# A change to a kernel

A Trainium2 kernel in raw Bass. Each change is traced through the code before it is run; then its result is given, and at the end why.

## The inputs

From the reference program:

~~~python
D_MODEL = 1024
BATCH = 1
SEQ = 512
DEPTH = 2
N_EVEN = (DEPTH + 1) // 2
N_ODD = DEPTH // 2
NORM_EPS = 1e-6
F32 = jnp.float32
GLA_HEADS = 4
GLA_DK = D_MODEL // 16
GLA_DV = D_MODEL // 8
GLA_RANK = 16
GLA_TAU = 16.0
GLA_CHUNK = 64
GLA_SIZES = (GLA_HEADS * GLA_DK, GLA_HEADS * GLA_DK, GLA_HEADS * GLA_DV, GLA_HEADS * GLA_DV, GLA_RANK)
GLA_COLS = 2 * GLA_HEADS * GLA_DK + 2 * GLA_HEADS * GLA_DV + GLA_RANK
RWKV_HEADS = 8
RWKV_N = 64
RWKV_WIDTH = RWKV_HEADS * RWKV_N
RWKV_LORA_W = 64
RWKV_LORA_A = 64
RWKV_LORA_G = 128
RWKV_CHUNK = 16
RWKV_DECAY_SCALE = 0.6065306597126334
RWKV_GN_EPS = RWKV_N * 1e-5
RWKV_L2_EPS = 1e-12
RWKV_SIZES = (RWKV_WIDTH, RWKV_LORA_W, RWKV_WIDTH, RWKV_WIDTH, RWKV_LORA_A, RWKV_LORA_G)
RWKV_COLS = 3 * RWKV_WIDTH + RWKV_LORA_W + RWKV_LORA_A + RWKV_LORA_G
AB_COLS = GLA_COLS + RWKV_COLS
LRU_WIDTH = D_MODEL // 2
LRU_BLOCKS = 4
LRU_BLOCK = LRU_WIDTH // LRU_BLOCKS
LRU_C = 8.0
LRU_CONV = 4
MLSTM_HEADS = 4
MLSTM_CONV = 4
def setup_inputs(seed=0):
    out = dict(first_inputs(seed))
    for name, value in second_inputs(seed + 1).items():
        if name != "x":
            out[name + "_2"] = value
    return out
def setup_inputs(seed=0):
    import zlib
    import numpy as np
    out = dict(_drawn_inputs(seed))
    spreads = {}
    factors = {'mem_norm_g': 5.264,
     'gla_norm_g': 3.405,
     'rwkv_k_k': 8.0,
     'rwkv_k_a': 3.49,
     'rwkv_ln_g': 4.152,
     'rwkv_ln_b': 3.166,
     'lru_gate_b': 8.0,
     'mlstm_conv_b': 4.287,
     'mlstm_norm_g': 5.082,
     'norm_xattn_g': 8.0,
     'ffn_conv_b': 2.83,
     'b_ada_2': 2.948,
     'norm1_w_2': 5.186,
     'lam_q1_2': 5.978,
     'lam_k1_2': 5.108,
     'lam_k2_2': 4.812,
     'subln_w_2': 6.831,
     'norm2_w_2': 3.315,
     'b_router_2': 4.874,
     'b1_2': 8.0,
     'b2_2': 64.0,
     'normf_w_2': 7.65}
    for name, (base, spread) in spreads.items():
        noise = np.random.default_rng([zlib.crc32(name.encode()), seed]).standard_normal(out[name].shape)
        drawn = base * np.exp(spread * noise) if base else spread * noise
        out[name] = jnp.asarray(drawn.astype(out[name].dtype))
    for name, factor in factors.items():
        out[name] = (out[name] * factor).astype(out[name].dtype)
    return out
~~~

## The kernel

This version passes the check below. Parts that the changes do not touch are left out, as marked.

~~~python
from contextlib import ExitStack
import numpy as np
import concourse.bass as bass
from concourse import mybir
F32 = mybir.dt.float32
F32R = mybir.dt.float32r
I32 = mybir.dt.int32
U32 = mybir.dt.uint32
ALU = mybir.AluOpType
ACT = mybir.ActivationFunctionType
AX = mybir.AxisListType
P = 128
D = 1024
KB = D // P
T = 512
TT = T // P
# ... lines 17 to 24 left out
EPS = 1e-6
GN_EPS = 64 * 1e-5
# ... lines 27 to 43 left out
N_VEC = _at
MATS = ["ident", "ones", "blk64", "s16u", "s16l", "off16u", "s64u", "i64u", "causal_neg", "causal_neg_t", "rot",
        "before", "iota"]
N_CONST = len(MATS) * P + T
def constant_matrices():
# ... lines 49 to 60 left out
    restart = np.tile((np.arange(T) % 64 != 0).astype(np.float32), (P, 1))
# ... lines 62 to 73 left out
class Tally:
    def __init__(self, sem):
        self.sem, self.total = sem, 0
    def plan(self, n):
        base = self.total
        self.total += n
        return base
class Chain:
    def __init__(self, eng, sem):
        self.eng, self.sem, self.count, self.shift = eng, sem, 0, 0
    def link(self, ins):
# ... lines 85 to 94 left out
XN_AT = RING_AT + RING * KB * P
PROJ_AT = XN_AT + KB * T
MIX_AT = PROJ_AT + 28 * T
VEC_SB = MIX_AT + KB * T
CONST_AT = VEC_SB + 544
SMALL_AT = CONST_AT + N_CONST
# ... lines 101 to 103 left out
def program(nc, d, out):
    ctx = ExitStack()
    with ctx:
# ... lines 107 to 109 left out
        banks = ctx.enter_context(nc.psum_tensor("banks", [P, 8, 512], F32))
# ... lines 111 to 137 left out
        XN = region(XN_AT, KB, T)
        PROJ = region(PROJ_AT, 28, T)
        MIX = region(MIX_AT, KB, T)
        vecs = region(VEC_SB, N_VEC + 3)
        consts = region(CONST_AT, N_CONST)
        mat = {n: consts[:, i * P:(i + 1) * P] for i, n in enumerate(MATS)}
        restart = consts[:, len(MATS) * P:]
        small = region(SMALL_AT, 1536)
        def S(tile, n=1, at=0):
            return region(SCR_AT + tile * T + at, n, T)
        def vec(name, j=0, n=1):
            return vecs[:, VEC_AT[name] + j:VEC_AT[name] + j + n]
        eps = {v: vecs[:, N_VEC + n:N_VEC + n + 1] for n, v in enumerate((EPS, GN_EPS, L2_EPS))}
# ... lines 151 to 156 left out
        bank_free = Tally(sem("bank_free"))
# ... lines 158 to 165 left out
        pe_step = Tally(sem("pe_step"))
        dve_step = Tally(sem("dve_step"))
        act_step = Tally(sem("act_step"))
        out_stored = sem("out_stored")
        chain_sem = {"act": sem("act_order"), "dve": sem("dve_order")}
        link = {}
# ... lines 172 to 177 left out
        def need(eng, name):
            eng.wait_ge(*aux_sem[name])
        stages = []
        pool_work = []
        def flat(ap):
            return ap.rearrange("p a b -> p (a b)")
        PARTS = ((0, 0), (0, 1), (1, 0))
        chunk_split = split_tensor("chunk_split", SCR_AT + 8 * T, 2 * KB * P)
        def blocks_of(name, at, n=KB):
# ... lines 187 to 196 left out
        class Linear:
            def __init__(self, n_tiles, split, tokens=T, fresh=True, blocks=KB, banked=True):
                self.n, self.split, self.tokens, self.fresh = n_tiles, split, tokens, fresh
                self.c0 = chunks.plan(n_tiles)
                self.f0 = bank_free.plan(n_tiles if banked else 0)
                self.x0 = x_blocks.plan(blocks if fresh else 0)
# ... lines 203 to 206 left out
            def freed(self, j):
                return self.f0 + 4 + j + 1
# ... lines 209 to 214 left out
        def chunk_rest(dve, lin, j):
            n = lin.c0 + j
            dve.wait_ge(chunk_hi.sem, n + 1)
            at = (n % 2) * KB * P
            dve.tensor_tensor(chunk_split[:, 1, at:at + KB * P], flat(ring[:, n % RING]), chunk_split[:, 0, at:at + KB * P],
                              ALU.subtract).then_inc(chunk_taken.sem, 1)
# ... lines 221 to 226 left out
        def x_rest(dve, lin, k, x, gain=None):
            dve.wait_ge(x_hi.sem, lin.x0 + k + 1)
            hi, lo = (lin.split[part][k][:, 0:lin.tokens] for part in range(2))
            if gain is None:
                dve.tensor_tensor(lo, x, hi, ALU.subtract).then_inc(x_lo.sem, 1)
            else:
                dve.scalar_tensor_tensor(lo, x, gain, hi, ALU.mult, ALU.subtract).then_inc(x_lo.sem, 1)
        def tile_products(pe, lin, j):
            pe.wait_ge(bank_free.sem, lin.f0 + j + 1)
# ... lines 236 to 255 left out
        class RowRoots:
            def __init__(self, tokens, squares, roots, bank, by_token=None):
                self.tokens, self.squares, self.roots, self.bank, self.by_token = tokens, squares, roots, bank, by_token
                self.b_sq, self.b_added = sq_ready.plan(KB), squares_added.plan(1)
                self.b_sum, self.b_root = sum_ready.plan(1), root_ready.plan(1)
        def square(act, norm, k, x):
            act.activation(norm.squares[k][:, 0:norm.tokens], x, ACT.Square).then_inc(sq_ready.sem, 1)
# ... lines 263 to 281 left out
        def take_roots(act, norm):
            act.wait_ge(sum_ready.sem, norm.b_sum + 1)
            ins = act.activation(norm.roots, banks[:, norm.bank, 0:norm.tokens], ACT.Sqrt, bias=eps[EPS], scale=1.0 / D)
            if norm.by_token is not None:
                ins = act.activation(norm.by_token, banks[:, norm.bank + 1, 0:norm.tokens // P], ACT.Sqrt, bias=eps[EPS],
                                     scale=1.0 / D)
# ... lines 288 to 295 left out
        def linear(n_tiles, x, evac, place="scratch", fresh=True):
            lin = Linear(n_tiles, x_split[place], fresh=fresh)
            def pe(pe):
                for j in range(n_tiles):
                    tile_products(pe, lin, j)
            def act(act):
                for j in range(n_tiles):
                    chunk_high(act, lin, j)
                    if j == 0 and fresh:
                        for k in range(KB):
                            x_high(act, lin, k, x(k))
            def dve(dve):
                for j in range(n_tiles):
# ... lines 309 to 312 left out
                    if j:
                        dve.wait_ge(chunk_used.sem, lin.used(j - 1))
                        evac(dve, j - 1, lin.bank(j - 1)).then_inc(bank_free.sem, 1)
                dve.wait_ge(chunk_used.sem, lin.used(n_tiles - 1))
                evac(dve, n_tiles - 1, lin.bank(n_tiles - 1)).then_inc(bank_free.sem, 1)
            stages.append({"pe": pe, "act": act, "dve": dve})
        def row(buf, i, j):
            return buf[:, 4 * i + j, :]
# ... lines 321 to 340 stand in the diff
                    need(act, f"x{k // 2}")
                    x_high(act, values, k, x[k], gain[k])
                chunk_high(act, values, 1)
                for k in range(KB):
                    square(act, norm, k, x[k])
                    if k == 3:
# ... lines 347 to 356 stand in the diff
                    x_rest(dve, values, k, x[k], gain[k])
                chunk_rest(dve, values, 1)
                for k in range(KB):
                    add_square(dve, norm, k)
                    if k == 3:
                        chunk_rest(dve, values, 2)
                chunk_rest(dve, values, 3)
                chunk_rest(dve, rest, 0)
                invert_roots(dve, norm)
                dve.wait_ge(chunk_used.sem, values.used(3))
                for tt in range(TT):
                    dve.tensor_scalar(PROJ[:, 0:4, tt * P:(tt + 1) * P], banks[:, 4 + tt, :].rearrange("p (h c) -> p h c", c=P),
                                      norm.by_token[:, tt:tt + 1], None, ALU.mult)
                def out(j):
                    dst, bank = PROJ[:, 4 + j, :], rest.bank(j)
                    dve.wait_ge(chunk_used.sem, rest.used(j))
                    if j < FIRST_SHIFTED:
                        ins = dve.tensor_tensor(dst, bank, norm.roots, ALU.mult)
                    else:
                        y = turned[j % 2]
                        link["dve"](dve.tensor_tensor(y, bank, norm.roots, ALU.mult))
# ... lines 378 to 387 stand in the diff
        at_values = Tally(sem("attention_values"))
        def attention(layer):
            kT = flat(XN[:, 0:4, :]).rearrange("p (k t) -> p k t", k=KB)
            v_tok = flat(XN[:, 4:8, :]).rearrange("p (t c) -> p t c", t=2)
            q = PROJ[:, 0:8, :]
            prob = [flat(S(2 * h, 2)).rearrange("p (t k) -> p t k", t=TT) for h in range(4)]
            probT = [S(16 + 2 * h, 2) for h in range(4)]
            low, total = S(34)[:, 0, 0:16], S(34)[:, 0, 16:32]
            scale = 256 ** -0.5
            mem, mem_gain = [PROJ[:, k // 2, M * (k % 2):M * (k % 2) + M] for k in range(KB)], [vec("mem_g", k) for k in range(KB)]
# ... lines 398 to 414 left out
            def pe(pe):
                def scores(h):
                    pe.wait_ge(bank_free.sem, queries.freed(2 * h + 1))
                    if h >= 2:
                        pe.wait_ge(at_exp.sem, exps_done + h - 1)
                    for tt in range(TT):
                        for kk in range(2):
                            mm = pe.matmul(score_bank(h, tt), q[:, 2 * h + kk, tt * P:(tt + 1) * P], kT[:, 2 * h + kk, :],
                                           start=kk == 0, stop=kk == 1)
                    mm.then_inc(at_scored.sem, 1)
# ... lines 425 to 457 left out
                pe.wait_ge(bank_free.sem, queries.freed(5))
                for c in range(8):
                    if c == 4:
                        pe.wait_ge(bank_free.sem, queries.freed(7))
# ... lines 462 to 470 left out
            def act(act):
                def exponential(h):
                    act.wait_ge(at_low.sem, lows + h + 1)
                    for tt in range(TT):
                        ins = act.activation(prob[h][:, tt, :], score_bank(h, tt), ACT.Exp,
                                             bias=low[:, 4 * h + tt:4 * h + tt + 1], scale=scale,
# ... lines 477 to 670 left out
        class LastInput:
            def __init__(self, h_base):
# ... lines 673 to 788 left out
        def layer_end(layer, after=None):
# ... lines 790 to 818 left out
                aux("bias", (h_ready.sem, h_base + KB), [(flat(S(25, 4)), d["bias"])])
# ... lines 820 to 823 left out
            def pe(pe):
# ... lines 825 to 853 left out
                if after:
                    beside = mixer.pe(pe, next_lin.freed)
# ... lines 856 to 866 left out
            def act(act):
# ... lines 868 to 910 left out
                if after:
                    beside = mixer.act(act, next_lin.freed)
# ... lines 913 to 926 left out
            def dve(dve):
# ... lines 928 to 1006 left out
                beside = mixer.dve(dve, next_lin.freed)
# ... lines 1008 to 1022 left out
        def norm(src, dst, gain, tokens=T, scratch=None, needs=None, shift=None):
            sq = scratch if scratch is not None else S(0, KB)
            tts = tokens // P
            spread, roots = sq[:, 1, 0:tokens], sq[:, 2, 0:tts]
# ... lines 1027 to 1029 left out
            def act(act):
                if needs:
                    need(act, needs)
                for k in range(KB):
                    act.activation(sq[:, k, 0:tokens], src[:, k, 0:tokens], ACT.Square).then_inc(sq_ready.sem, 1)
                for work in early["act"]:
                    work(act)
                act.wait_ge(sum_ready.sem, b_sum + 1)
                act.activation(roots, banks[:, 6, 0:tts], ACT.Sqrt, bias=eps[EPS], scale=1.0 / D)\
                    .then_inc(root_ready.sem, 1)
            def pe(pe):
                pe.wait_ge(squares_added.sem, b_added + 1)
                for tt in range(tts):
                    mm = pe.matmul(banks[:, 6, tt:tt + 1], sq[:, 0, tt * P:(tt + 1) * P], mat["ones"][:, 0:1],
                                   start=True, stop=True)
                mm.then_inc(sum_ready.sem, 1)
                pe.wait_ge(spread_ready.sem, b_spread + 1)
                for tt in range(tts):
                    mm = pe.transpose(banks[:, 7, tt * P:(tt + 1) * P], spread[:, tt * P:(tt + 1) * P], mat["ident"])
                mm.then_inc(rstd_turned.sem, 1)
# ... lines 1050 to 1072 left out
        def head_norm(o, dst, gain, gate=None, scale=1.0):
            sq, rstd, y, spread, roots = S(8, 4), S(12, 4), S(16, 4), S(0, 4), S(24)[:, 0, 0:4 * TT]
            b_sq, b_sum, b_root = sq_ready.plan(4), sum_ready.plan(4), root_ready.plan(4)
            b_spread, b_turned, b_out = spread_ready.plan(4), rstd_turned.plan(4), rstd_out.plan(4)
            def act(act):
                for h in range(4):
                    act.activation(sq[:, h, :], o(h), ACT.Square).then_inc(sq_ready.sem, 1)
                for h in range(4):
                    act.wait_ge(sum_ready.sem, b_sum + h + 1)
                    act.activation(roots[:, TT * h:TT * (h + 1)], banks[:, h, 0:TT], ACT.Sqrt, bias=eps[EPS], scale=1.0 / P)\
                        .then_inc(root_ready.sem, 1)
                for h in range(4):
                    act.wait_ge(rstd_turned.sem, b_turned + h + 1)
                    act.copy(rstd[:, h, :], banks[:, h, :]).then_inc(rstd_out.sem, 1)
# ... lines 1087 to 1098 left out
            def dve(dve):
                L = link["dve"]
                for h in range(4):
                    hs = roots[:, TT * h:TT * (h + 1)]
                    dve.wait_ge(root_ready.sem, b_root + h + 1)
                    L(dve.reciprocal(hs, hs))
                    dve.tensor_copy(spread[:, h, :].rearrange("p (t c) -> p t c", c=P),
                                    hs.unsqueeze(2).to_broadcast([P, TT, P])).then_inc(spread_ready.sem, 1)
                for h in range(4):
                    dve.wait_ge(rstd_out.sem, b_out + h + 1)
                    g = gain(h) if gain else scale
                    last = y[:, h, :] if gate else dst[:, h, :]
                    ins = dve.scalar_tensor_tensor(last, o(h), g, rstd[:, h, :], ALU.mult, ALU.mult)
                    if gate:
# ... lines 1113 to 1227 stand in the diff
                for c in range(4):
                    at = 8 * tt + 2 * c
                    mm = pe.matmul(banks[:, bank, at:at + 2], sq[:, c, tt * P:(tt + 1) * P], halves, start=True, stop=True)
            return mm
        def turn_spread(pe, spread, bank):
            for c in range(4):
                for tt in range(TT):
                    mm = pe.transpose(banks[:, bank + c, tt * P:(tt + 1) * P], spread[:, tt, c * P:(c + 1) * P], mat["ident"])
# ... lines 1236 to 1239 left out
        def rwkv_prepare():
            r, k, v, wa, gl = PROJ[:, 13:17, :], PROJ[:, 17:21, :], PROJ[:, 21:25, :], PROJ[:, 25, :], PROJ[:, 26, :]
            gate, bonus = RW["gate"], RW["bonus"]
            sig, G, b, kk, t = S(0, 4), S(4, 4), S(8, 4), S(12, 4), S(28, 4)
            spread, roots = S(24, 4), S(33)[:, 0, 0:32]
            a_dec, b_inv, k_inv, end = RW["a_dec"], RW["b_inv"], RW["k_inv"], MIX[:, 4:8, :]
            p0, v0, a0 = pe_step.plan(8), dve_step.plan(12), act_step.plan(8)
# ... lines 1247 to 1253 left out
            def pe(pe):
                pe.wait_ge(act_step.sem, a0 + 1)
# ... lines 1256 to 1259 left out
                pe.wait_ge(act_step.sem, a0 + 4)
# ... lines 1261 to 1265 left out
                turn_spread(pe, spread, 4).then_inc(pe_step.sem, 1)
# ... lines 1267 to 1274 left out
                for n in range(2):
                    pe.wait_ge(dve_step.sem, v0 + 9 + n)
                    if n == 0:
                        pe.wait_ge(act_step.sem, a0 + 8)
                    transposes(pe, 0 + 4 * n, end if n == 0 else RW["k_end_t"]).then_inc(pe_step.sem, 1)
            def act(act):
                L = link["act"]
                act.activation(wa[0:64, :], wa[0:64, :], ACT.Tanh).then_inc(act_step.sem, 1)
                act.activation(gl, gl, ACT.Sigmoid).then_inc(act_step.sem, 1)
                act.wait_ge(dve_step.sem, v0 + 1)
                act.activation(flat(t), flat(kk), ACT.Square).then_inc(act_step.sem, 1)
# ... lines 1286 to 1290 left out
                ins.then_inc(act_step.sem, 1)
                act.wait_ge(pe_step.sem, p0 + 2)
                act.activation(roots, banks[:, 4, 0:32], ACT.Sqrt, bias=eps[L2_EPS]).then_inc(act_step.sem, 1)
# ... lines 1294 to 1296 left out
                act.activation(flat(RW["e_inv"]), flat(G), ACT.Exp, scale=DECAY).then_inc(act_step.sem, 1)
                act.activation(flat(RW["e_end"]), flat(RW["e_end"]), ACT.Exp, scale=-DECAY).then_inc(act_step.sem, 1)
# ... lines 1299 to 1301 left out
                ins.then_inc(act_step.sem, 1)
            def dve(dve):
                L = link["dve"]
                step = dve_step.sem
                for c in range(4):
                    ins = dve.tensor_scalar(kk[:, c, :], k[:, c, :], vec("k_k", c), None, ALU.mult)
                ins.then_inc(step, 1)
                dve.wait_ge(act_step.sem, a0 + 4)
                for c in range(4):
                    ins = dve.tensor_tensor_scan(G[:, c, :], restart, sig[:, c, :], 0.0, ALU.mult, ALU.add)
                ins.then_inc(step, 1)
                dve.wait_ge(step, v0 + 2)
                dve.tensor_tensor(flat(RW["e_exc"]), flat(G), flat(sig), ALU.subtract)
                Gc = flat(G).rearrange("p (c l) -> p c l", l=64)
                dve.tensor_tensor(flat(RW["e_end"]).rearrange("p (c l) -> p c l", l=64),
                                  Gc[:, :, 63:64].to_broadcast([P, 32, 64]), Gc, ALU.subtract).then_inc(step, 1)
                dve.wait_ge(act_step.sem, a0 + 5)
# ... lines 1319 to 1341 left out
                dve.tensor_copy(RW["v_tok"], banks[:, 4:8, :]).then_inc(step, 1)
# ... lines 1343 to 1353 left out
        RW = {
# ... lines 1355 to 1368 left out
        def rwkv_solve():
            ON_DVE, ON_ACT = (1, 2, 3, 4, 5, 8, 9, 10), (2, 3, 4, 6, 7, 11)
            p0 = pe_step.plan(4 * 22)
            v0, a0 = dve_step.plan(4 * 2 * len(ON_DVE)), act_step.plan(4 * 2 * len(ON_ACT))
            a_dec, b_inv, k_inv, r_dec = RW["a_dec"], RW["b_inv"], RW["k_inv"], PROJ[:, 13:17, :]
            a_tok, v_tok = RW["a_tok"], RW["v_tok"]
# ... lines 1375 to 1486 left out
        def rwkv_scan():
# ... lines 1488 to 1493 left out
            def pe(pe):
                heads = [(a, q, slice(64 * q, 64 * q + 64), slice(64 * (2 * a + q), 64 * (2 * a + q) + 64))
                         for a in range(4) for q in range(2)]
                for c in range(8):
# ... lines 1498 to 1506 left out
                    for a, q, r, hc in heads:
                        mm = pe.matmul(banks[r, a, w], St[r, a, :], r_dec[r, a, w], start=True, stop=False,
                                       skip_group_check=True)
                    mm.then_inc(pe_step.sem, 1)
                    pe.wait_ge(dve_step.sem, v0 + 2 * c + 2)
                    for a, q, r, hc in heads:
                        o = banks[r, 4, 64 * a:64 * a + 64]
                        pe.matmul(o, RW["k_end_tok"][rows, tt, hc], RW["v_tok"][rows, tt, hc], start=True, stop=False,
                                  skip_group_check=True)
# ... lines 1516 to 1545 left out
            def pe(pe):
                for a in range(4):
                    mm = pe.matmul(banks[:, a, :], mat["blk64"], y[:, a, :], start=True, stop=True)
                mm.then_inc(pe_step.sem, 1)
                pe.wait_ge(act_step.sem, a0 + 1)
                head_sums(pe, t, 4).then_inc(pe_step.sem, 1)
                pe.wait_ge(dve_step.sem, v0 + 2)
                turn_spread(pe, spread, 4).then_inc(pe_step.sem, 1)
            def act(act):
                act.wait_ge(dve_step.sem, v0 + 1)
                act.activation(flat(t), flat(yc), ACT.Square).then_inc(act_step.sem, 1)
                act.wait_ge(pe_step.sem, p0 + 2)
                act.activation(roots, banks[:, 4, 0:32], ACT.Sqrt, bias=eps[GN_EPS], scale=1.0 / 64).then_inc(act_step.sem, 1)
# ... lines 1559 to 1590 left out
            def __init__(self):
                self.x, self.g = PROJ[:, 0:4, :], PROJ[:, 4:8, :]
                self.xc, self.r, self.i_gate, self.th = S(0, 4), S(4, 4), XN[:, 0:4, :], XN[:, 4:8, :]
                self.w, self.h = PROJ[:, 17:21, :], PROJ[:, 21:25, :]
                self.gate_w = flat(MIX[:, 4:6, :])
                rate = PROJ[:, 25, 0:48].rearrange("p (n c) -> p n c", c=4)
                self.e, self.v, self.dd, self.eq, self.sp, self.neg, self.pos, self.ab = (rate[:, n, :] for n in range(8))
# ... lines 1598 to 1753 left out
                def scores(h):
                    for j in range(TT):
                        b, c = in_bank[j]
                        mm = pe.matmul(banks[:, 1 + b, c:c + wide[j]], k[:, h, P * j:P * (j + 1)], q[:, h, P * j:T],
                                       start=True, stop=True)
                    mm.then_inc(ml_scored, 1)
# ... lines 1760 to 1884 left out
                def scores(h):
                    r = slice(64 * (h % 2), 64 * (h % 2) + 64)
                    pe.wait_ge(dve_step.sem, v0 + 1 + max(0, h - 1))
                    for j in range(TT):
                        b, c = in_bank[j]
                        mm = pe.matmul(banks[:, 3 * (h % 2) + b, c:c + wide[j]], qk[r, 2 + h // 2, P * j:P * (j + 1)],
                                       qk[r, h // 2, P * j:T], start=True, stop=True)
                    mm.then_inc(pe_step.sem, 1)
# ... lines 1893 to 1901 left out
            def act(act):
                act.activation(flat(g), flat(g), ACT.Silu)
                for h in range(4):
                    act.wait_ge(pe_step.sem, p0 + (4 + 2 * h if h < 3 else 9))
                    act.copy(y[:, h, :], banks[:, 6 + h % 2, :]).then_inc(act_step.sem, 1)
# ... lines 1907 to 1935 left out
                def scores(n):
                    h, t = steps[n]
                    if n >= 2:
                        pe.wait_ge(df_scaled, n - 1)
                    for m in range(2):
                        r = slice(64 * m, 64 * m + 64)
                        mm = pe.matmul(banks[:, 2 * (n % 2) + m, 0:P * (t + 1)], q[r, h, P * t:P * (t + 1)],
                                       k[r, h, 0:P * (t + 1)], start=True, stop=True)
                    mm.then_inc(df_scored, 1)
# ... lines 1945 to 2167 left out
                pe.matmul(banks[:, 3, 0:E_N], mat["ones"][0:E_N, :], starts, start=True, stop=True).then_inc(pe_step.sem, 1)
# ... lines 2169 to 2236 left out
                dve.tensor_scalar(starts, mat["before"][0:E_N, 0:E_N], n_blocks, float(P), ALU.mult, ALU.mult).then_inc(step, 1)
# ... lines 2238 to 2284 left out
        def expert_items():
# ... lines 2286 to 2426 left out
            def pool(pool):
# ... lines 2428 to 2443 left out
                pool.sem_inc(y_free, 1)
# ... lines 2445 to 2451 left out
                with pool.Fori(0, last) as i:
# ... lines 2453 to 2456 left out
                    pool.sem_inc(y_free, 1)
# ... lines 2458 to 2460 left out
        def expert_loads(sp):
# ... lines 2462 to 2464 left out
            def bias(e, i):
# ... lines 2466 to 2504 left out
        def add_experts():
            b2 = flat(S(10, 2))[0:E_N, :]
            def pe(pe):
                for m in range(KB):
                    pe.matmul(banks[:, m, :], b2[:, m * P:(m + 1) * P], gatesT, start=True, stop=True).then_inc(b2_ready, 1)
                pe.wait_ge(sums_landed, 64)
                for tt in range(TT):
                    pe.wait_ge(b2_added, 2 * tt + 2)
                    for k in range(KB):
                        mm = pe.transpose(banks[:, 2 * tt + k // 4, (k % 4) * P:(k % 4 + 1) * P],
                                          sums_tok[:, tt, k * P:(k + 1) * P], mat["ident"])
                    mm.then_inc(sums_turned, 1)
            def dve(dve):
# ... lines 2518 to 2522 left out
                for tt in range(TT):
                    dve.wait_ge(sums_turned, tt + 1)
                    for k in range(KB):
                        w = slice(tt * P, (tt + 1) * P)
                        dve.scalar_tensor_tensor(H[:, k, w], banks[:, 2 * tt + k // 4, (k % 4) * P:(k % 4 + 1) * P],
                                                 MOD[:, 40 + k:41 + k], H[:, k, w], ALU.mult, ALU.add)
            stages.append({"pe": pe, "dve": dve})
        aux("vectors", 0, [(vecs, d["vectors"])])
        for n in range(4):
            aux(f"x{n}", 0, [(flat(H[:, 2 * n:2 * n + 2, :]), d["x"][:, 2 * n * T:2 * (n + 1) * T])])
        aux("constants", 0, [(consts, d["consts"])])
# ... lines 2534 to 2540 stand in the diff
        aux("mem0", len(stages), [(flat(PROJ[:, 0:4, :]), d["mem"])])
        rwkv_finish()
        layer_end(0, after=(17, "mix_g1", lambda j: PROJ[:, j, :], RgLru(), 8, 10, 3))
        aux("mem1", len(stages), [(flat(PROJ[:, 0:4, :]), d["mem"])])
        mlstm()
        layer_end(1)
        retention()
        differential()
        linear(8, lambda k: MIX[:, k, :], lambda dve, j, bank: dve.scalar_tensor_tensor(
# ... lines 2550 to 2569 left out
        def _(sp):
# ... lines 2571 to 2581 left out
            sp.wait_ge(stage_done, 3 * len(stages))
# ... lines 2583 to 2585 left out
        def _(pool):
# ... lines 2587 to 2599 left out
        def _(pe):
            pe.sem_inc(chunk_used.sem, 2)
            pe.sem_inc(chunk_taken.sem, RING)
# ... lines 2603 to 2609 left out
        def _(act):
# ... lines 2611 to 2618 left out
        def _(dve):
            chain["dve"] = Chain(dve, chain_sem["dve"])
            link["dve"] = chain["dve"].link
            dve.sem_inc(bank_free.sem, 4)
# ... lines 2623 to 2661 left out
    def put(name, x, at=0):
# ... lines 2663 to 2694 left out
        at = 4 * (n % 32)
# ... lines 2696 to 2733 left out
~~~

## The check

Each version is built for the chip and then run in the instruction-level simulator with its race detector on. The run must end, and the outputs must be finite and agree with the reference within bounds. A version can fail by a data race, a semaphore race, a deadlock, NaN or inf, wrong values, a read of memory that it has not written, or a refusal by the build. The simulator fills memory that was never written with NaN and refuses most reads of bytes that still belong to an earlier tile.

## Change 1, to the kernel above

~~~diff
--- before.py
+++ after.py
@@ -321,20 +321,214 @@
         def own_share(dve):
             link["dve"](dve.tensor_scalar(vec("mu_own", 0, 24), vec("mu", 0, 24), -1.0, 1.0, ALU.mult, ALU.add))
         FIRST_SHIFTED = 9
+        class Gla:
+            def __init__(self):
+                self.v_tok, self.q, self.k, self.g, self.a_lr = (PROJ[:, 0:4, :], PROJ[:, 4:6, :], PROJ[:, 6:8, :], PROJ[:, 8:12, :],
+                                                                 PROJ[:, 12, :])
+                self.la, self.z_abs, self.G = S(0, 2), S(2, 2), S(4, 2)
+                self.k_inv, self.si_at, self.eg, self.en, self.end_tok = S(2, 2), S(0, 4), XN[:, 0:2, :], XN[:, 2:4, :], XN[:, 2:4, :]
+                self.st = flat(XN[:, 4:8, :]).rearrange("p (a c e) -> p a c e", a=2, c=8)
+                self.si = flat(self.si_at).rearrange("p (a c e) -> p a c e", a=2, c=8)
+                self.sT, self.q_pad, self.gated, self.sq, self.spread = MIX[:, 4:8, :], MIX[:, 0:4, :], MIX[:, 4:8, :], S(0, 4), XN[:, 4:8, :]
+                self.roots = S(34)[:, 0, 0:16]
+                self.p0, self.v0, self.a0 = pe_step.plan(10), dve_step.plan(14), act_step.plan(11)
+            def pe(self, pe, ready):
+                step, p0, v0, a0 = pe_step.sem, self.p0, self.v0, self.a0
+                pe.wait_ge(bank_free.sem, ready)
+                pe.wait_ge(dve_step.sem, v0 + 1)
+                for a in range(2):
+                    mm = pe.matmul(banks[:, 4 + a, :], small[0:16, 1024 + a * P:1024 + (a + 1) * P], self.a_lr[0:16, :],
+                                   start=True, stop=True)
+                mm.then_inc(step, 1)
+                for _ in range(7):
+                    yield
+                pe.wait_ge(dve_step.sem, v0 + 6)
+                for a in range(2):
+                    for tt in range(TT):
+                        mm = pe.transpose(banks[:, 6 + a, tt * P:(tt + 1) * P], self.k[:, a, tt * P:(tt + 1) * P], mat["ident"])
+                mm.then_inc(step, 1)
+                def scores(h):
+                    r = slice(64 * (h % 2), 64 * (h % 2) + 64)
+                    for tt in range(TT):
+                        w = slice(tt * P, (tt + 1) * P)
+                        mm = pe.matmul(banks[:, 4 + h, w], self.k_inv[r, h // 2, w], self.q[r, h // 2, w], start=True, stop=True)
+                    mm.then_inc(step, 1)
+                scores(0)
+                scores(1)
+                yield
+                pe.wait_ge(act_step.sem, a0 + 5)
+                scores(2)
+                scores(3)
+                yield
+                pe.wait_ge(dve_step.sem, v0 + 10)
+                for a in range(2):
+                    for c in range(8):
+                        r = slice(64 * (c % 2), 64 * (c % 2) + 64)
+                        for h in (2 * a, 2 * a + 1):
+                            o = banks[64 * (h % 2):64 * (h % 2) + 64, 4 + 2 * a + c % 2, (c // 2) * P:(c // 2 + 1) * P]
+                            mm = pe.matmul(o, self.end_tok[r, a, (c // 2) * P + 64 * (h % 2):(c // 2) * P + 64 * (h % 2) + 64],
+                                           self.v_tok[r, h, (c // 2) * P:(c // 2 + 1) * P], start=True, stop=True)
+                mm.then_inc(step, 1)
+                yield
+                yield
+                pe.wait_ge(act_step.sem, a0 + 7)
+                pe.wait_ge(dve_step.sem, v0 + 11)
+                for h in range(4):
+                    for tt in range(TT):
+                        w = slice(tt * P, (tt + 1) * P)
+                        pe.matmul(banks[:, 4 + h, w], self.v_tok[:, h, w], self.sT[:, h, w], start=True, stop=False,
+                                  skip_group_check=True)
+                        for c in (2 * tt, 2 * tt + 1):
+                            w = slice(c * 64, (c + 1) * 64)
+                            mm = pe.matmul(banks[:, 4 + h, w], self.st[:, h // 2, c, :], self.q_pad[:, h, w], start=False, stop=True,
+                                           skip_group_check=True)
+                mm.then_inc(step, 1)
+                yield
+                pe.wait_ge(dve_step.sem, v0 + 12)
+                pe.wait_ge(act_step.sem, a0 + 10)
+                for h in range(4):
+                    for tt in range(TT):
+                        at = TT * h + tt
+                        mm = pe.matmul(banks[:, 4, at:at + 1], self.sq[:, h, tt * P:(tt + 1) * P], mat["ones"][:, 0:1],
+                                       start=True, stop=True)
+                mm.then_inc(step, 1)
+                yield
+                pe.wait_ge(dve_step.sem, v0 + 13)
+                for h in range(4):
+                    for tt in range(TT):
+                        mm = pe.transpose(banks[:, 4 + h, tt * P:(tt + 1) * P], self.spread[:, h, tt * P:(tt + 1) * P], mat["ident"])
+                mm.then_inc(step, 1)
+            def act(self, act):
+                L, step, p0, v0 = link["act"], act_step.sem, self.p0, self.v0
+                act.wait_ge(dve_step.sem, v0 + 2)
+                L(act.activation(flat(self.z_abs), flat(self.la), ACT.Abs))
+                L(act.activation(flat(self.z_abs), flat(self.z_abs), ACT.Exp, scale=-1.0))
+                yield
+                act.activation(flat(self.z_abs), flat(self.z_abs), ACT.Ln, bias=1.0).then_inc(step, 1)
+                yield
+                yield
+                act.wait_ge(dve_step.sem, v0 + 3)
+                act.activation(flat(self.eg), flat(self.G), ACT.Exp, scale=1.0 / 16)
+                act.activation(flat(self.en), flat(self.G), ACT.Exp, scale=-1.0 / 16).then_inc(step, 1)
+                yield
+                act.wait_ge(dve_step.sem, v0 + 4)
+                act.activation(flat(self.la), flat(self.la), ACT.Exp, scale=1.0 / 16).then_inc(step, 1)
+                yield
+                act.wait_ge(dve_step.sem, v0 + 5)
+                for h in range(4):
+                    r = slice(64 * (h % 2), 64 * (h % 2) + 64)
+                    ins = act.copy(self.q_pad[r, h, :], self.q[r, h // 2, :])
+                ins.then_inc(step, 1)
+                yield
+                act.wait_ge(pe_step.sem, p0 + 2)
+                act.copy(self.end_tok[:, 0, :], banks[:, 6, :])
+                act.copy(self.end_tok[:, 1, :], banks[:, 7, :]).then_inc(step, 1)
+                for h in range(2):
+                    act.activation(self.g[:, h, :], self.g[:, h, :], ACT.Silu)
+                yield
+                for h in range(2, 4):
+                    ins = act.activation(self.g[:, h, :], self.g[:, h, :], ACT.Silu)
+                ins.then_inc(step, 1)
+                yield
+                act.wait_ge(pe_step.sem, p0 + 7)
+                for a in range(2):
+                    ins = act.copy(self.si[:, a].rearrange("p (c b) e -> p b c e", b=2),
+                                   banks[:, 4 + 2 * a:6 + 2 * a, :].rearrange("p b (c e) -> p b c e", c=4))
+                ins.then_inc(step, 1)
+                yield
+                yield
+                act.wait_ge(pe_step.sem, p0 + 8)
+                for h in range(4):
+                    ins = act.activation(self.sq[:, h, :], banks[:, 4 + h, :], ACT.Square)
+                    if h % 2:
+                        ins.then_inc(step, 1)
+                act.sem_inc(step, 1)
+                yield
+                act.wait_ge(pe_step.sem, p0 + 9)
+                act.activation(self.roots, banks[:, 4, 0:16], ACT.Sqrt, bias=eps[EPS], scale=1.0 / P).then_inc(step, 1)
+            def dve_clear(self, dve):
+                dve.memset(flat(self.q_pad), 0.0)
+                dve.memset(self.st[:, :, 0, :], 0.0).then_inc(dve_step.sem, 1)
+            def dve(self, dve):
+                L, step, p0, a0 = link["dve"], dve_step.sem, self.p0, self.a0
+                la, G = self.la, self.G
+                dve.wait_ge(pe_step.sem, p0 + 1)
+                for a in range(2):
+                    ins = dve.tensor_scalar(la[:, a, :], banks[:, 4 + a, :], vec("gla_b", a), None, ALU.add)
+                ins.then_inc(step, 1)
+                yield
+                yield
+                dve.wait_ge(act_step.sem, a0 + 1)
+                L(dve.scalar_tensor_tensor(flat(la), flat(la), 0.0, flat(self.z_abs), ALU.min, ALU.subtract))
+                L(dve.tensor_tensor_scan(G[:, 0, :], restart, la[:, 0, :], 0.0, ALU.mult, ALU.add))
+                yield
+                dve.tensor_tensor_scan(G[:, 1, :], restart, la[:, 1, :], 0.0, ALU.mult, ALU.add).then_inc(step, 1)
+                dve.wait_ge(step, self.v0 + 3)
+                Gc = flat(G).rearrange("p (c l) -> p c l", l=64)
+                dve.tensor_tensor(flat(la).rearrange("p (c l) -> p c l", l=64), Gc[:, :, 63:64].to_broadcast([P, 16, 64]),
+                                  Gc, ALU.subtract).then_inc(step, 1)
+                yield
+                yield
+                dve.wait_ge(act_step.sem, a0 + 2)
+                L(dve.tensor_tensor(flat(self.k_inv), flat(self.k), flat(self.en), ALU.mult))
+                dve.scalar_tensor_tensor(flat(self.q), flat(self.q), 0.125, flat(self.eg), ALU.mult, ALU.mult).then_inc(step, 1)
+                yield
+                dve.wait_ge(act_step.sem, a0 + 3)
+                dve.tensor_tensor(flat(self.k), flat(self.k), flat(la), ALU.mult).then_inc(step, 1)
+                yield
+                for h in range(4):
+                    dve.wait_ge(pe_step.sem, p0 + 3 + h)
+                    dve.tensor_tensor(self.sT[:, h, :].rearrange("p (a l) -> p a l", l=P),
+                                      banks[:, 4 + h, :].rearrange("p (a l) -> p a l", l=P),
+                                      mat["i64u"].unsqueeze(1).to_broadcast([P, TT, P]), ALU.mult).then_inc(step, 1)
+                    if h == 1:
+                        yield
+                yield
+                yield
+                dve.wait_ge(act_step.sem, a0 + 7)
+                dec = flat(self.eg).rearrange("p (a c l) -> p a c l", a=2, l=64)
+                for c in range(1, 8):
+                    for a in range(2):
+                        ins = dve.scalar_tensor_tensor(self.st[:, a, c, :], self.st[:, a, c - 1, :], dec[:, a, c - 1, 63:64],
+                                                       self.si[:, a, c - 1, :], ALU.mult, ALU.add)
+                    if c < 7:
+                        L(ins)
+                ins.then_inc(step, 1)
+                yield
+                dve.wait_ge(pe_step.sem, p0 + 8)
+                dve.wait_ge(act_step.sem, a0 + 6)
+                for h in range(4):
+                    ins = dve.scalar_tensor_tensor(self.gated[:, h, :], banks[:, 4 + h, :], vec("gla_ng", h), self.g[:, h, :],
+                                                   ALU.mult, ALU.mult)
+                ins.then_inc(step, 1)
+                yield
+                dve.wait_ge(act_step.sem, a0 + 11)
+                L(dve.reciprocal(self.roots, self.roots))
+                dve.tensor_copy(flat(self.spread).rearrange("p (n c) -> p n c", c=P), self.roots.unsqueeze(2).to_broadcast([P, 16, P]))\
+                   .then_inc(step, 1)
+                yield
+                dve.wait_ge(pe_step.sem, p0 + 10)
+                for h in range(4):
+                    ins = dve.tensor_tensor(MIX[:, h, :], self.gated[:, h, :], banks[:, 4 + h, :], ALU.mult)
+                ins.then_inc(step, 1)
         def mixers_in():
             x = [H[:, k, :] for k in range(KB)]
             gain = [vec("mix_g0", k) for k in range(KB)]
             values, rest = Linear(4, x_split["scratch"], banked=False), Linear(23, x_split["scratch"], fresh=False)
             norm = RowRoots(T, [S(k)[:, 0, :] for k in range(KB)], S(32)[:, 0, :], 0, S(33)[:, 0, 0:TT])
             turned = [S(6 + n)[:, 0, :] for n in range(2)]
+            gla = Gla()
             def pe(pe):
                 for c in range(4):
                     token_products(pe, values, c, range(4, 8))
                     if c == 2:
                         sum_squares(pe, norm)
                 pe.wait_ge(root_ready.sem, norm.b_root + 1)
+                beside = gla.pe(pe, rest.freed(FIRST_SHIFTED - 1))
                 for j in range(rest.n):
                     tile_products(pe, rest, j)
+                    if j >= FIRST_SHIFTED:
+                        next(beside, None)
             def act(act):
                 chunk_high(act, values, 0)
                 for k in range(KB):
@@ -347,10 +541,16 @@
                         chunk_high(act, values, 2)
                 chunk_high(act, values, 3)
                 take_roots(act, norm)
+                beside = gla.act(act)
                 for j in range(rest.n):
                     chunk_high(act, rest, j)
+                    if j >= FIRST_SHIFTED + 3:
+                        next(beside, None)
+                for _ in beside:
+                    pass
             def dve(dve):
                 own_share(dve)
+                gla.dve_clear(dve)
                 chunk_rest(dve, values, 0)
                 for k in range(KB):
                     need(dve, f"x{k // 2}")
@@ -378,10 +578,17 @@
                         link["dve"](dve.tensor_scalar(dst, y, vec("mu_own", j), None, ALU.mult))
                         ins = dve.scalar_tensor_tensor(dst[:, 1:T], y[:, 0:T - 1], vec("mu", j), dst[:, 1:T], ALU.mult, ALU.add)
                     ins.then_inc(bank_free.sem, 1)
+                chunk_rest(dve, rest, 1)
+                beside = gla.dve(dve)
                 for j in range(1, rest.n):
-                    chunk_rest(dve, rest, j)
                     out(j - 1)
+                    if j + 1 < rest.n:
+                        chunk_rest(dve, rest, j + 1)
+                    if j >= FIRST_SHIFTED + 1:
+                        next(beside, None)
                 out(rest.n - 1)
+                for _ in beside:
+                    pass
             stages.append({"pe": pe, "act": act, "dve": dve})
         at_scored, at_low, at_exp, at_prob = (Tally(sem(f"attention_{n}")) for n in ("scored", "low", "exp", "prob"))
         at_turned, at_copied, at_output, at_mixed = (Tally(sem(f"attention_{n}")) for n in ("turned", "copied", "output", "mixed"))
@@ -1113,115 +1320,6 @@
                         L(ins)
                         dve.tensor_tensor(dst[:, h, :], y[:, h, :], gate(h), ALU.mult)
             stages.append({"pe": pe, "act": act, "dve": dve})
-        def gla():
-            v_tok, q, k, g, a_lr = PROJ[:, 0:4, :], PROJ[:, 4:6, :], PROJ[:, 6:8, :], PROJ[:, 8:12, :], PROJ[:, 12, :]
-            z_abs, la, G, k_inv, q_dec, k_end = S(0, 2), S(2, 2), S(4, 2), S(6, 2), S(8, 2), S(10, 2)
-            eg, en, ee, end_tok, sT = S(12, 2), S(14, 2), S(16, 2), S(18, 2), S(20, 4)
-            states = S(24, 4)
-            st = flat(states).rearrange("p (a c e) -> p a c e", a=2, c=8)
-            q_pad = S(28, 4)
-            si = flat(XN[:, 0:4, :]).rearrange("p (a c e) -> p a c e", a=2, c=8)
-            p0, v0, a0 = pe_step.plan(7), dve_step.plan(10), act_step.plan(4)
-            def pe(pe):
-                for a in range(2):
-                    mm = pe.matmul(banks[:, a, :], small[0:16, 1024 + a * P:1024 + (a + 1) * P], a_lr[0:16, :],
-                                   start=True, stop=True)
-                mm.then_inc(pe_step.sem, 1)
-                pe.wait_ge(dve_step.sem, v0 + 4)
-                for a in range(2):
-                    for tt in range(TT):
-                        mm = pe.transpose(banks[:, 2 + a, tt * P:(tt + 1) * P], k_end[:, a, tt * P:(tt + 1) * P], mat["ident"])
-                mm.then_inc(pe_step.sem, 1)
-                for h in range(4):
-                    r = slice(64 * (h % 2), 64 * (h % 2) + 64)
-                    for tt in range(TT):
-                        w = slice(tt * P, (tt + 1) * P)
-                        mm = pe.matmul(banks[:, 4 + h, w], k_inv[r, h // 2, w], q_dec[r, h // 2, w], start=True, stop=True)
-                    mm.then_inc(pe_step.sem, 1)
-                pe.wait_ge(dve_step.sem, v0 + 5)
-                for a in range(2):
-                    for c in range(8):
-                        r = slice(64 * (c % 2), 64 * (c % 2) + 64)
-                        for h in (2 * a, 2 * a + 1):
-                            o = banks[64 * (h % 2):64 * (h % 2) + 64, 2 * a + c % 2, (c // 2) * P:(c // 2 + 1) * P]
-                            mm = pe.matmul(o, end_tok[r, a, (c // 2) * P + 64 * (h % 2):(c // 2) * P + 64 * (h % 2) + 64],
-                                           v_tok[r, h, (c // 2) * P:(c // 2 + 1) * P], start=True, stop=True)
-                mm.then_inc(pe_step.sem, 1)
-                pe.wait_ge(act_step.sem, a0 + 4)
-                pe.wait_ge(dve_step.sem, v0 + 10)
-                for h in range(4):
-                    for tt in range(TT):
-                        w = slice(tt * P, (tt + 1) * P)
-                        pe.matmul(banks[:, 4 + h, w], v_tok[:, h, w], sT[:, h, w], start=True, stop=False,
-                                  skip_group_check=True)
-                        for c in (2 * tt, 2 * tt + 1):
-                            w = slice(c * 64, (c + 1) * 64)
-                            pe.matmul(banks[:, 4 + h, w], st[:, h // 2, c, :], q_pad[:, h, w], start=False, stop=True,
-                                      skip_group_check=True)
-            def act(act):
-                L = link["act"]
-                need(act, "vectors")
-                act.wait_ge(dve_step.sem, v0 + 1)
-                L(act.activation(flat(z_abs), flat(la), ACT.Abs))
-                L(act.activation(flat(z_abs), flat(z_abs), ACT.Exp, scale=-1.0))
-                act.activation(flat(z_abs), flat(z_abs), ACT.Ln, bias=1.0).then_inc(act_step.sem, 1)
-                act.wait_ge(dve_step.sem, v0 + 2)
-                act.activation(flat(eg), flat(G), ACT.Exp, scale=1.0 / 16)
-                act.activation(flat(en), flat(G), ACT.Exp, scale=-1.0 / 16).then_inc(act_step.sem, 1)
-                act.wait_ge(dve_step.sem, v0 + 3)
-                act.activation(flat(ee), flat(la), ACT.Exp, scale=1.0 / 16).then_inc(act_step.sem, 1)
-                for h in range(4):
-                    act.activation(g[:, h, :], g[:, h, :], ACT.Silu)
-                act.wait_ge(dve_step.sem, v0 + 4)
-                for h in range(4):
-                    r = slice(64 * (h % 2), 64 * (h % 2) + 64)
-                    ins = act.copy(q_pad[r, h, :], q_dec[r, h // 2, :])
-                ins.then_inc(act_step.sem, 1)
-            def dve(dve):
-                L = link["dve"]
-                dve.memset(flat(q_pad), 0.0)
-                dve.wait_ge(pe_step.sem, p0 + 1)
-                for a in range(2):
-                    ins = dve.tensor_scalar(la[:, a, :], banks[:, a, :], vec("gla_b", a), None, ALU.add)
-                ins.then_inc(dve_step.sem, 1)
-                dve.wait_ge(act_step.sem, a0 + 1)
-                L(dve.scalar_tensor_tensor(flat(la), flat(la), 0.0, flat(z_abs), ALU.min, ALU.subtract))
-                for a in range(2):
-                    ins = dve.tensor_tensor_scan(G[:, a, :], restart, la[:, a, :], 0.0, ALU.mult, ALU.add)
-                ins.then_inc(dve_step.sem, 1)
-                dve.wait_ge(dve_step.sem, v0 + 2)
-                Gc = flat(G).rearrange("p (c l) -> p c l", l=64)
-                dve.tensor_tensor(flat(la).rearrange("p (c l) -> p c l", l=64), Gc[:, :, 63:64].to_broadcast([P, 16, 64]),
-                                  Gc, ALU.subtract).then_inc(dve_step.sem, 1)
-                dve.wait_ge(act_step.sem, a0 + 2)
-                dve.scalar_tensor_tensor(flat(q_dec), flat(q), 0.125, flat(eg), ALU.mult, ALU.mult)
-                dve.tensor_tensor(flat(k_inv), flat(k), flat(en), ALU.mult)
-                dve.wait_ge(act_step.sem, a0 + 3)
-                dve.tensor_tensor(flat(k_end), flat(k), flat(ee), ALU.mult).then_inc(dve_step.sem, 1)
-                dve.wait_ge(pe_step.sem, p0 + 2)
-                dve.tensor_copy(end_tok[:, 0, :], banks[:, 2, :])
-                dve.tensor_copy(end_tok[:, 1, :], banks[:, 3, :]).then_inc(dve_step.sem, 1)
-                for h in range(4):
-                    dve.wait_ge(pe_step.sem, p0 + 3 + h)
-                    dve.tensor_tensor(sT[:, h, :].rearrange("p (a l) -> p a l", l=P),
-                                      banks[:, 4 + h, :].rearrange("p (a l) -> p a l", l=P),
-                                      mat["i64u"].unsqueeze(1).to_broadcast([P, TT, P]), ALU.mult).then_inc(dve_step.sem, 1)
-                dve.wait_ge(pe_step.sem, p0 + 7)
-                for a in range(2):
-                    ins = dve.tensor_copy(si[:, a].rearrange("p (c b) e -> p b c e", b=2),
-                                          banks[:, 2 * a:2 * a + 2, :].rearrange("p b (c e) -> p b c e", c=4))
-                L(ins)
-                L(dve.memset(flat(states), 0.0))
-                dec = flat(eg).rearrange("p (a c l) -> p a c l", a=2, l=64)
-                for c in range(1, 8):
-                    for a in range(2):
-                        ins = dve.scalar_tensor_tensor(st[:, a, c, :], st[:, a, c - 1, :], dec[:, a, c - 1, 63:64],
-                                                       si[:, a, c - 1, :], ALU.mult, ALU.add)
-                    if c < 7:
-                        L(ins)
-                ins.then_inc(dve_step.sem, 1)
-            stages.append({"pe": pe, "act": act, "dve": dve})
-            head_norm(lambda h: banks[:, 4 + h, :], MIX, lambda h: vec("gla_ng", h), lambda h: g[:, h, :])
         def head_sums(pe, sq, bank):
             halves = mat["blk64"].rearrange("p (q c) -> p q c", c=64)[:, :, 0]
             for tt in range(TT):
@@ -2534,7 +2632,6 @@
         aux("small0", 0, [(small[:, 0:1280], d["small0"])])
         loads.append((0, None, clear_rows))
         mixers_in()
-        gla()
         rwkv_prepare()
         rwkv_solve()
         rwkv_scan()
~~~

### Trace

1. Hunks in the diff's order.
   - Hunk 1 adds class `Gla`: scratch S(0..5) and S(34), XN, MIX, PROJ 0..12, PSUM banks 4..7, `pe_step.plan(10)`, `dve_step.plan(14)`, `act_step.plan(11)`. In `mixers_in`, PE starts its generator at j >= 9.
   - Hunk 2 steps the ACT generator from j >= 12 and drains it after the loop. DVE gains `dve_clear` (memsets of MIX[0:4] and part of XN).
   - Hunk 3 moves `chunk_rest(j+1)` after `out(j-1)` and steps the DVE generator from j >= 10.
   - Hunk 4 removes `gla()` and its `head_norm` call.
   - Hunk 5 removes the call to `gla()`.

2. Semaphore counts.
   - PE: gate product 1, transposes 2, scores 3..6, chunk states 7, output 8, sums 9, turned spread 10. That matches 10.
   - DVE: clear 1, la 2, G 3, end 4, q 5, k 6, sT 7..10, states 11, gated 12, spread 13, MIX 14. That matches 14.
   - ACT: Ln 1, en 2, end exp 3, q_pad 4, end_tok 5, Silu 6, si 7, squares 8 and 9 (h = 1 and 3), `act.sem_inc(step, 1)` 10, roots 11. That matches 11.
   - Can the bare `sem_inc` fire early and release PE? The Trainium skill's PSUM page says a sequencer increment does not signal completion. Here `pe.wait_ge(act_step.sem, a0 + 10)` needs all three increments, two of them carried by squares, so an early one cannot satisfy it. No wait names a0+8 or a0+9.

3. Generator trips.
   - PE: j=9 runs the gate product; 10..15 are idle; 16 runs transposes and scores 0, 1; 17 scores 2, 3; 18 states; 19 idle; 20 output; 21 sums; 22 turned spread. All of it is emitted by j=22.
   - DVE: j=10 la; 12 and 13 scans; 15 k_inv and q; 16 k; 17 and 18 sT; 20 states; 21 gated; 22 spread. MIX follows `out(22)`.
   - ACT: j=12 Abs and Exp; 13 Ln; 15 eg and en; 16 end exp; 17 q_pad; 18 end_tok; 19 the rest of Silu; 20 si; 22 squares. Roots follow the loop.

4. Does the interleaving deadlock?
   - First trip: PE j=9 waits `rest.freed(8)`, given by DVE's `out(8)`, which needs only tile 8.
   - Middle: PE j=16 waits v0+6. DVE j=16 first does `out(15)` and `chunk_rest(17)`. ACT's chunk 17 comes after its j=16 step, which waits v0+4 from DVE j=13. The cycle is broken.
   - PE j=17 waits a0+5, from ACT j=18. ACT there waits p0+2, already issued at PE j=16.
   - PE j=18 waits v0+10. DVE j=18 needs ACT chunk 19, then p0+6, both available.
   - Last: DVE j=21 needs ACT chunk 22, then p0+8 from PE j=20. PE j=21 waits v0+12 and a0+10. DVE j=22 waits a0+11, which follows p0+9. PE j=22 then waits v0+13. No cycle shows in the printed waits. The inner lines of `chunk_high` are left out.

5. SBUF aliases.
   - `k_inv` on `z_abs`: DVE consumed `z_abs` under `L` before writing.
   - `end_tok` on `en`: ACT waits p0+2, PE waited v0+6, and DVE read `en` before v0+5.
   - `si` over la and k_inv: ACT waits p0+7, after the scores.
   - `sq` on `si`: PE waited v0+11 before p0+8.
   - `gated` on `sT`: written after p0+8.
   - `spread` on `st`: written after a0+11, hence after PE's output products.
   - `turned` is S(6), S(7) and G is S(4), S(5), so they are disjoint. All these close.

6. In-place operands and first writes. k_inv reads k under `L` before `k *= la`. Only `st[:, :, 0, :]` is cleared, but c = 1..7 are each written before PE's v0+11. q_pad's unused halves are zeroed by `dve_clear`. DVE's reads of q and k follow its wait on p0+1, and PE issued that only after `freed(8)`. Each is closed by a named wait.

7. Loads. PE now reads `small[0:16, 1024:1280]` within the first stage, and no wait on "small0" is printed. The removed `gla` had none either. Engine preambles and `aux` are left out, so this stays undecided and bears no weight.

8. PSUM writes against reads. `bank_free` starts at 4, consistent with `rest` rotating over four banks; the `bank` method itself is left out. `values` banks 4..7 are evacuated by DVE before `out(8)`.
   - Scores 0, 1 enter banks 4, 5 after v0+6, past DVE's la reads.
   - Scores 2, 3 enter 6, 7 after a0+5, past ACT's copies.
   - States wait v0+10; output waits a0+7; sums wait v0+12 and a0+10; turned spread waits v0+13. DVE's spread itself waited a0+11, so ACT's roots read of bank 4 is past. All writes are ordered.

9. PSUM reads against reads. After the output products both engines read the same four banks. ACT has `act.wait_ge(pe_step.sem, p0 + 8)`, then `act.activation(self.sq[:, h, :], banks[:, 4 + h, :], ACT.Square)` for h = 0..3. DVE has `dve.wait_ge(pe_step.sem, p0 + 8)`, `dve.wait_ge(act_step.sem, a0 + 6)`, then `scalar_tensor_tensor(self.gated[:, h, :], banks[:, 4 + h, :], ...)` in the same order 4, 5, 6, 7.
   - Does anything order the two? DVE's ACT wait is a0+6, the last Silu, emitted at ACT j=19. Square increments are a0+8 and a0+9, and DVE waits on neither before gating. ACT waits on no DVE count after v0+5.
   - Could the chunk waits separate them? DVE j=21 runs `chunk_rest(22)`, which waits for ACT's chunk 22; ACT issues that just before its squares. That puts DVE's gating after ACT's chunk 22, not after its squares. It tends to align the two.
   - The PSUM page of the Trainium skill says ScalarE and VectorE on one bank and quadrant at once raise `PSUM_COLLISION`, reads against reads included. All 128 partitions of banks 4..7 are involved.

10. The replaced code compared. The removed `head_norm` read the output on DVE only after `rstd_out`, which ACT posted after its squares. That ordering is gone. The square increments inside the h loop now have no separate reader on DVE.

11. Values. `gated` is output times gain times Silu(g). The final multiply applies the turned reciprocal root per token from `spread[:, h, tt*P:(tt+1)*P]`, with column index 4h+tt on both sides. Algebra matches the old path, and each DVE operation takes one PSUM input.

12. Weighing. Counts, generators, aliases and PSUM writes close. The one open fault is ACT's Square and DVE's gating reading banks 4..7 with no order between them, both released by p0+8. A PSUM bank conflict is the forecast. The remaining doubt is whether the race detector counts two reads; the unseen wait for `small0` adds a little more.

Verdict before the run: it fails with a data race (chance of passing: 34 in 100).

### Result

The version failed with a data race.

~~~text
PsumBankConflict: PSUM bank conflict (core 0): DVE READ(banks) and the earlier Activation READ(banks) both use PSUM bank 4, partitions 0-31, and nothing orders them: the earlier instruction is Activation instruction #64 and engine DVE is only synchronized with Activation instructions through #63.
Prior Instruction I-11147 : ACT Activation wait:S[pe_step]>=8 out=[dt.float32@scratch_set:[[17920, 128], [1, 512]]] in=[dt.float32@banks_set+2048:[[4096, 128], [1, 512]], 0, 1, 0] func=ActivationFunctionType.Square 
Current Instruction I-13353 : DVE TensorScalarPtr wait:S[act_step]>=6 out=[dt.float32@mixed_set+2048:[[4096, 128], [1, 512]]] in=[dt.float32@banks_set+2048:[[4096, 128], [1, 512]], dt.float32@tables_set+66:[[4256, 128], [1, 1]], dt.float32@projected_set+4096:[[14336, 128], [1, 512]]] op0=AluOpType.mult reverse0=False op1=AluOpType.mult reverse1=False apply_transpose=False is_tensor_scalar_addr=False is_scalar_tensor_tensor=True is_tensor_tensor_scan=False negate_second_output=False 
~~~

## Trying a fix

Step 9 found this fault. Activation instruction #64 is the first Square on bank 4, released by p0 + 8; DVE's current instruction is the first `self.gated` product, waiting for a0 + 6 and so synchronized only through #63. A wait for a0 + 10 covers every square.

~~~diff
--- before.py
+++ after.py
@@ -497,5 +497,5 @@
                 yield
                 dve.wait_ge(pe_step.sem, p0 + 8)
-                dve.wait_ge(act_step.sem, a0 + 6)
+                dve.wait_ge(act_step.sem, a0 + 10)
                 for h in range(4):
                     ins = dve.scalar_tensor_tensor(self.gated[:, h, :], banks[:, 4 + h, :], vec("gla_ng", h), self.g[:, h, :],
~~~

The count a0 + 10 needs both square increments and the bare one, so all four reads precede the gating. It also covers the Silu at a0 + 6, and no total changes. ACT's squares need only p0 + 8, and DVE has finished `chunk_rest` for tile 22 before it waits, so no cycle arises. The roots increment follows p0 + 9, which PE posts after a0 + 10. The doubt is a later fault in the sums, the turned spread or the next stage. Chance of passing: 84 in 100.

The patched version passed the check.

The run confirms that a wait for `a0 + 10` orders every Square before the gating; the patched version was not run on a chip. The patch cures the fault with more order than needed: bank 4 waits for all four squares, which gives up the overlap of squares and gating on different banks. The cause's "and so synchronized only through #63" is loose reasoning: `a0 + 6` is the last Silu, and DVE had already waited for `a0 + 7`, so #63 likely comes from the chunk 22 wait.

## Why change 1 failed

The deciding rule is the Trainium skill's PSUM page, which the message applies: ScalarE and VectorE on one bank and quadrant at once collide, reads against reads included. The page reports that such reads were measured on trn2 to raise the error and mostly to return wrong data, so on a chip the fault does harm when the two reads overlap. This version was not run on one.

The earlier kernel was protected by `head_norm`: DVE waited `rstd_out`, posted after ACT's squares.

The trace in hindsight. The forecast of a PSUM bank conflict was right. Step 9 decided it, and holds: it set DVE's wait against the increments of the Squares and found that the chunk 22 wait stops just short of them. The result settles step 12's doubt whether two reads count. The patched version keeps the same `small` read, so step 7's doubt closes in the simulator as well. Step 4 rests on the left-out body of `chunk_high`, and step 8 on the left-out `bank` method; the pass bears both out in the simulator. Step 7 named only a doubt, not a second fault.

To carry over. When ACT and DVE work that ran one after the other is merged so that both are released by the same PE count, check that some chain of waits orders their accesses wherever both touch the same PSUM bank and 32-partition quadrant, even where both only read.
